# A change to a kernel

A Trainium2 kernel in raw Bass. Each change is traced through the code before it is run; then its result is given, and at the end why.

## The inputs

From the reference program:

~~~python
D_MODEL = 1024
BATCH = 1
SEQ = 256
DEPTH = 2
HEAD_DIM = 64
N_HEADS = D_MODEL // HEAD_DIM
SB_HEADS = N_HEADS // 4
DIL_HEADS = N_HEADS - SB_HEADS
DIL_PATTERNS = ((128, 1), (512, 4), (2048, 16))
DIL_GROUP_HEADS = DIL_HEADS // len(DIL_PATTERNS)
OUT_WIDTH = (SB_HEADS + DIL_GROUP_HEADS) * HEAD_DIM
BLOCK = 128
N_BUCKETS = 32
MAX_DISTANCE = 2048
D_FF = 2816
RWKV_HEAD = 64
RWKV_HEADS = D_MODEL // RWKV_HEAD
D_DECAY_LORA = 64
D_AAA_LORA = 64
D_GATE_LORA = 160
NORM_EPS = 1e-6
GN_EPS = 64e-5
NEG_INF = -1e30
N_EVEN = (DEPTH + 1) // 2
N_ODD = DEPTH // 2
GRID_W = 64
CTX_LEN = 256
Q_BLOCK = 128
ROPE_THETA = 10000.0
EPS = 1e-6
N_MOD = 6
N_BRANCH = 3
CONV_DIM = 512
CONV_WIDTH = 31
MLA_HEADS = 8
MLA_Q_RANK = 384
MLA_KV_RANK = 256
MLA_NOPE = 64
MLA_ROPE = 32
MLA_V = 64
MLA_QK = MLA_NOPE + MLA_ROPE
GQA_HEADS = 8
GQA_KV_HEADS = 2
GQA_HEAD_DIM = 64
GQA_GROUP = GQA_HEADS // GQA_KV_HEADS
FFN_CONV_WIDTH = 3
MLA_SCALE = MLA_QK ** -0.5
def setup_inputs(seed=0):
    out = dict(first_inputs(seed))
    for name, value in second_inputs(seed + 1).items():
        if name != "x":
            out[name + "_2"] = value
    return out
def setup_inputs(seed=0):
    import zlib
    import numpy as np
    out = dict(_drawn_inputs(seed))
    spreads = {}
    factors = {'attn_q_norm': 7.578,
     'attn_k_norm': 7.41,
     'rw_w1': 8.0,
     'rw_w2': 8.0,
     'rw_a1': 3.104,
     'rw_a2': 3.08,
     'rw_kk': 5.546,
     'rw_lnx_g': 2.925,
     'rw_lnx_b': 8.0,
     'ctx_2': 4.494,
     'b_mod_2': 5.698,
     'g_norm1_2': 8.0,
     'g_norm2_2': 3.517,
     'b_gate_2': 8.0,
     'conv_dw_b_2': 8.0,
     'conv_ln_g_2': 8.0,
     'conv_ln_b_2': 8.0,
     'g_q_a_2': 8.0,
     'w_q_b_2': 3.815,
     'g_kv_a_2': 8.0,
     'g_mla_q_2': 8.0,
     'g_mla_k_2': 8.0,
     'g_gqa_q_2': 8.0,
     'g_gqa_k_2': 8.0,
     'ffn_dw_b_2': 8.0}
    for name, (base, spread) in spreads.items():
        noise = np.random.default_rng([zlib.crc32(name.encode()), seed]).standard_normal(out[name].shape)
        drawn = base * np.exp(spread * noise) if base else spread * noise
        out[name] = __import__('jax').numpy.asarray(drawn.astype(out[name].dtype))
    for name, factor in factors.items():
        out[name] = (out[name] * factor).astype(out[name].dtype)
    return out
~~~

## The kernel

This version passes the check below. Parts that the changes do not touch are left out, as marked.

~~~python
from contextlib import ExitStack
import concourse.bass as bass
import concourse.mybir as mybir
import numpy as np
F32 = mybir.dt.float32
F32R = mybir.dt.float32r
BF16 = mybir.dt.bfloat16
ALU = mybir.AluOpType
ACT = mybir.ActivationFunctionType
AX_X = mybir.AxisListType.X
P = 128
D = 1024
KT = D // P
S = 256
NT = S // P
HD = 64
FF = 2816
FPAIRS = FF // 256
# ... lines 19 to 21 left out
SB_HEADS, DIL_HEADS, GROUP = 4, 12, 4
# ... lines 23 to 25 left out
CONV, TAPS = 512, 31
QR, KVR = 384, 256
MH, NOPE, ROPE, QK = 8, 64, 32, 96
GH, GKV = 8, 2
DEPTH = 2
ROPE_COLS = 2 * P + 4 * S
FTILES = 3 * FPAIRS
# ... lines 33 to 37 left out
RING = 3
# ... lines 39 to 61 left out
def dilated_valid(head, dist):
    group = head // GROUP
# ... lines 64 to 126 left out
STREAM_H_AT = 29440
# ... lines 128 to 159 left out
def build(nc, d, out, ffn_tiles, stream_tiles):
    tiles = d["weights"].shape[0]
    ctx = ExitStack()
    with ctx:
# ... lines 164 to 195 left out
        latent_parts = [parts("latent_high", 25088, 4, S), parts("latent_low", 26112, 4, S)]
        grouped_parts = [parts("grouped_high", 27264, 4, S), parts("grouped_low", 28288, 4, S)]
        conv_parts = [parts("conv_high", 20992, 4, S), parts("conv_low", 22016, 4, S)]
        branch_parts = [parts("branch_high", 27264, KT, S), parts("branch_low", STREAM_H_AT, KT, S)]
        ps = ctx.enter_context(nc.psum_tensor("ps", [P, 8, 512], F32))
# ... lines 201 to 203 left out
        def C(name, n=P):
            return const[:, CCOL[name]:CCOL[name] + n]
        def carve(at, *shape, parts=P):
            n = int(np.prod(shape))
            v = arena[0:parts, at:at + n]
            if len(shape) == 2:
                v = v.rearrange("p (a b) -> p a b", a=shape[0])
            if len(shape) == 3:
                v = v.rearrange("p (a b c) -> p a b c", a=shape[0], b=shape[1])
            return v
# ... lines 214 to 263 left out
        by_chunk = lambda v: v.rearrange("p m (c t) -> p (m c) t", c=NT)
# ... lines 265 to 267 left out
        T_first = [carve(16384 + 1024 * c, RW_HEADS, HD, parts=HD) for c in range(NT)]
        Tt = [carve(18432, RW_HEADS, P), spare[:, 0, :].rearrange("p (n t) -> p n t", n=RW_HEADS)]
        MATRICES = NT * RW_HEADS
# ... lines 271 to 299 left out
        rden = carve(10468, 2, 2)
        rope = carve(10472, ROPE_COLS)
        rot_m, rot_g = rope[0:QK, 0:QK], rope[:, P:2 * P]
        cos_m, sin_m, cos_g, sin_g = [rope[:, 2 * P + S * i:2 * P + S * (i + 1)] for i in range(4)]
        k_m = carve(11752, MH, 2 * S)
        k_g = carve(15848, 2 * S)
        v_m = carve(16360, 2 * NT, MH * HD)
        v_g = carve(18408, 2 * NT, P)
        gates = carve(18944, 24, S)
        q_m = carve(25088, MH, S)
        q_g = carve(27136, 4, S)
        qa = carve(28160, 3, S)
        kva = carve(28928, 2, S)
        branches = carve(5240, KT, S)
        glu = carve(2048, 4, S + TAPS - 1)
        glu_gate = carve(3192, 4, S)
        conv = carve(4216, 4, S)
        sq_g = carve(5240, 5, S)
        stds = carve(6520, 2, S)
# ... lines 319 to 327 stand in the diff
                   dict(i=2, x=cx, cond=1, layer=1, slot=0, rope=False, full=False, ready="c_ready", need=2),
                   dict(i=3, x=x[:], cond=0, layer=1, slot=S, rope=True, full=True, ready="x_ready", need=8)]
        NORMS = {0: 6, 1: 8, 2: 10, 3: 11}
        FULL = {0: 0, 1: 1, 3: 2}
        HEADS = MH + GH
        MM_STREAM, MM_KEYS = 43, 8
        mm_first = 8 + 27
# ... lines 335 to 346 left out
        mod_in = [sem(f"mod_loaded{i}") for i in range(2)]
        NAMES = """freed const_loaded x_loaded gate_scaled normed_high normed_low squares_added zero_set act_step dve_step pool_step
            sq_ready ss_ready std_ready h_ready x_ready gate_ready up_ready gate_used act_ready last_act down_done bank_done h_scaled
            mm_ready mm_evac proj_ready side_in bias_mm bias_row bias_out bias_ready flip_ready flip_used
            v_ready v_evac qk_sq qk_normed merged_high merged_low sb_z sb_abs sb_log sb_sp sb_neg sb_cum sb_arg sb_w sb_o merged_ready
            dl_s dl_max dl_e dl_p dl_t dl_pt dl_o out_done
            kept_h mix_ready rw_pow rw_decay rw_factor rw_factors rw_sq table_ss table_sqrt table_inverse table_spread rw_r_out rw_rk rw_side bonus_sum bonus_done
# ... lines 354 to 360 stand in the diff
        @block.sync
        def _(sp):
            sp.dma_start(x[:], d["x"].rearrange("p (k t) -> p k t", k=KT)).then_inc(s["x_loaded"], 16)
            sp.dma_start(vec[:], d["vec"]).then_inc(s["x_loaded"], 16)
            for t in range(2):
                sp.dma_start(ring[:, t, :], d["weights"][t]).then_inc(loaded[t], 16)
            sp.dma_start(const[:], d["const"]).then_inc(s["const_loaded"], 16)
            sp.dma_start(ring[:, 2, :], d["weights"][2]).then_inc(loaded[2], 16)
            def refill(first, count, sem, at, step):
                rounds = count // RING
                if rounds > 1:
                    with sp.Fori(0, rounds) as r:
                        for t in range(RING):
                            to = (first + t) % RING
                            sp.wait_ge(sem, at + step * t + r * (step * RING))
                            sp.dma_start(ring[:, to, :], d["weights"][bass.ds(first + RING + t + r * RING, 1)].rearrange("a p n -> (a p) n"))\
                              .then_inc(loaded[to], 16)
                for t in range(rounds * RING if rounds > 1 else 0, count):
                    to = (first + t) % RING
                    sp.wait_ge(sem, at + step * t)
                    sp.dma_start(ring[:, to, :], d["weights"][first + RING + t]).then_inc(loaded[to], 16)
# ... lines 382 to 385 left out
            def behind_halves(t):
                split = t["halves"]
                both = lambda tile: 2 * tile in split and 2 * tile + 1 in split
# ... lines 389 to 401 left out
                refill(t["tile"] + again, upto - again, s["half_low"], t["half"] + split.index(2 * again) + 2, 2)
# ... lines 403 to 417 left out
        def _(pool):
            nc.gpsimd.memset(zero_row[:], 0.0).then_inc(s["zero_set"], 1)
            def ffn(n):
                if n == 0:
                    pool.wait_ge(s["const_loaded"], 16)
                if n == MOD_FFNS - 1:
                    pool.wait_ge(s["y_ready"], 1)
                    pool.dma_start(cx.rearrange("p k t -> p (k t)"), d["ctx"]).then_inc(s["side_in"], 16)
                    pool.dma_start(rope, d["rope"]).then_inc(s["side_in"], 16)
                if n:
                    pool.wait_ge(s["x_ready"], (0, 2, 3, 5)[n] * QUARTERS)
                for c in range(2):
                    pool.dma_start(cond_row[c], d["cond"][:, c * D:(c + 1) * D].broadcast_to((P, D))).then_inc(s["cond_in"], 16)
# ... lines 431 to 477 left out
        def _(pe):
# ... lines 479 to 514 left out
            def ffn(n, h_need, ahead=None):
                base, t0, u0 = n * FPAIRS, ffn_tiles[n], n * FTILES
# ... lines 517 to 594 left out
                def down(t, i, buf, j, last=False):
                    pe.wait_ge(s["act_ready"], base + j + 1)
# ... lines 597 to 615 left out
                def pair(half, i, of):
                    t, j = 2 + 3 * half, 2 * i + half
                    bank = 2 * ((half + 1) % 2)
                    project(t, i, bank, of).then_inc(s["gate_ready"], 1)
                    if plain and half == 0 and isinstance(i, int):
                        pe.wait_ge(s["std_ready"], h_need)
                    project(t + 1, i, bank + 1, of).then_inc(s["up_ready"], 1)
# ... lines 623 to 726 left out
            def attention():
# ... lines 728 to 793 left out
                def scores(js):
                    for j in js:
                        if j >= 2:
                            pe.wait_ge(s["dl_pt"], j - 1)
                    for g in range(3):
                        for part in range(2):
                            for j in js:
                                at, r, hh = 1 + 3 * ((j + 1) % 2) + g, rows_of(j), GROUP * g + j
                                q, k = qk[r, 4 + hh // 2, :], qk[r, 10 + hh // 2, :]
                                if part == 0:
                                    pe.matmul(ps[:, at, 0:P], q[:, 0:P], k[:, 0:P], start=True, stop=True)
                                    continue
                                mm = pe.matmul(ps[:, at, P:SBW], q[:, P:S], k, start=True, stop=True)
                                if g == 2:
                                    mm.then_inc(s["dl_s"], 1)
# ... lines 809 to 1189 left out
            def latent_key_sums(t):
                pe.wait_ge(s["mk_sq"], t["i"] + 1)
# ... lines 1192 to 1194 left out
                mm.then_inc(s["mk_ss"], 1)
            def stream(t):
                i, full, slot = t["i"], t["full"], t["slot"]
                flat = lambda v: v.rearrange("p a b -> p (a b)")
# ... lines 1199 to 1224 left out
                if full:
                    def query_sums(at):
# ... lines 1227 to 1229 left out
                        elif at < 14:
                            b, tt = (at - 6) // 2, at % 2
                            to = 2 + 4 * b + tt
# ... lines 1233 to 1243 left out
                for p in range(MH // 4):
# ... lines 1245 to 1252 left out
                for k in range(2):
                    wv = w.take(4)
                    for tt in range(NT):
# ... lines 1256 to 1264 left out
                if full:
                    n = FULL[i]
                    pe.wait_ge(s["mq_sq"], n + 1)
                    def head_sums(at):
                        mm = pe.matmul(ps[:, 6, at:at + 1], halves_of(sq[0:QK, at // 2, :], at % 2), C("ones", 1)[0:QK], start=True, stop=True)
                        if at == 2 * MH - 1:
                            mm.then_inc(s["mq_ss"], 1)
                    split_one((0, 1), among=head_sums)
                    split_pairs(1)
                    pe.wait_ge(s["q_summed"], n + 1)
                latent_key_sums(t)
                gates_at()
                if t["rope"]:
                    r = 2 * t["layer"]
                    pe.wait_ge(s["mk_std"], i + 1)
                    for b in range(4):
                        mm = pe.matmul(ps[0:QK, 4 + b, :], rot_m, flat(q_m[0:QK, 2 * b:2 * b + 2, :]), start=True, stop=True)
                    mm.then_inc(s["rot_m_done"], 1)
                    gates_at()
                    pe.wait_ge(s["in_normed"], 2 * i + 2)
                    pe.wait_ge(s["rot_used"], r + 1)
                    for b in range(2):
                        pe.matmul(ps[:, 4 + b, :], rot_g, flat(q_g[:, 2 * b:2 * b + 2, :]), start=True, stop=True)
                    pe.matmul(ps[:, 6, 0:S], rot_g, k_g[:, slot:slot + S], start=True, stop=True).then_inc(s["rot_m_done"], 1)
                    gates_at()
                    pe.wait_ge(s["mk_normed"], i + 1)
                    pe.wait_ge(s["rot_used"], r + 2)
                    for b in range(4):
                        mm = pe.matmul(ps[0:QK, 4 + b, :], rot_m, k_m[0:QK, 2 * b:2 * b + 2, slot:slot + S], start=True, stop=True)
                    mm.then_inc(s["rot_m_done"], 1)
# ... lines 1295 to 1297 left out
                keys = slot + S
                base = HEADS * n
                def head(j):
                    if j < MH:
                        return q_m[0:QK, j, :], k_m[0:QK, j, 0:keys], j // 2, j % 2
                    b, half = (j - MH) // 2, (j - MH) % 2
                    r = slice(half * HD, (half + 1) * HD)
                    return q_g[r, b, :], k_g[r, 0:keys], b, half
                two_banks = lambda j: 2 * ((j + 2) % 3)
                def scores(j):
# ... lines 1308 to 1318 stand in the diff
                                              prob[:, j % 2, tt, c * P:(c + 1) * P], C("ident"))
                    mm.then_inc(s["at_t"], 1)
                def weigh(j, part):
                    pe.wait_ge(s["at_pt"], base + j + 2)
                    if j == MH // 2 and 0 in part:
                        pe.wait_ge(s["mm_evac"], mm_n[0])
                    if j == MH and 0 in part:
                        pe.wait_ge(s["part_high"], 8 * n + 1)
                    for c in part:
                        for i in (j, j + 1):
                            _, _, b, half = head(i)
                            o = ps[half * HD:(half + 1) * HD, 6 + b // 2, (b % 2) * S:(b % 2 + 1) * S]
                            v = v_m[:, c, i * HD:(i + 1) * HD] if i < MH else v_g[:, c, half * HD:(half + 1) * HD]
                            mm = pe.matmul(o, v, pT[i % 4][:, c, :], start=(c == 0), stop=(c == keys // P - 1), skip_group_check=True)
                            if c == keys // P - 1:
                                mm.then_inc(s["at_o"], 1)
                chunks = range(keys // P)
# ... lines 1336 to 1344 left out
                            mm_n[0] += 1
                pe.wait_ge(s["roped"], n + 1)
                scores(0)
                gate_blocks(0, 5)
                pe.wait_ge(s["mm_evac"], mm_n[0])
                scores(1)
                scores(2)
# ... lines 1352 to 1364 stand in the diff
                        pe.wait_ge(s["glu_in"], 4 * (n + 1))
                        for k in range(4):
                            mm = pe.matmul(ps[:, 4, 0:S], C("ones"), conv[:, k, :], start=(k == 0), stop=(k == 3))
                        mm.then_inc(s["glu_sum"], 1)
                    if behind == 2:
                        pe.wait_ge(s["glu_sq"], n + 1)
                        for k in range(4):
                            mm = pe.matmul(ps[:, 5, 0:S], C("ones"), sq[:, k, :], start=(k == 0), stop=(k == 3))
                        mm.then_inc(s["glu_ss"], 1)
                def branch(number, moving, behind=None):
                    pe.wait_ge(s["part_low"], 7 * n + number)
# ... lines 1376 to 1386 left out
                branch(1, latent_parts, behind=channel_sums)
                branch(2, grouped_parts)
# ... lines 1389 to 1397 left out
                pe.wait_ge(s["part_low"], 7 * n + 5)
# ... lines 1399 to 1403 left out
                for q in (2, 3):
                    pe.wait_ge(s["part_low"], 7 * n + 4 + q)
# ... lines 1406 to 1433 left out
        def _(actv):
# ... lines 1435 to 1445 left out
            def norm_root(n, bank, which):
                actv.wait_ge(s["ss_ready"], n + 1)
                a(std[:, which, 0:S], ps[:, bank, 0:S], ACT.Sqrt, bias=NORM_EPS, scale=1.0 / D).then_inc(s["std_ready"], 1)
# ... lines 1449 to 1461 left out
            def splitter(n):
                t0 = ffn_tiles[n]
                def high(t, i=0):
                    at, to = (t0 + t) % RING, (t0 + t) % 2
# ... lines 1466 to 1468 left out
                    for cols in (slice(0, TILE // 2), slice(TILE // 2, TILE)):
                        a(w_parts[:, to, 0, cols], ring[:, at, cols], ACT.Copy).then_inc(s["w_high"], 1)
# ... lines 1471 to 1474 left out
            def ffn(n, h_need, need, ahead=None):
                base = n * FPAIRS
# ... lines 1477 to 1493 left out
                def step(j, buf, i, t, tiles=3):
                    actv.wait_ge(s["gate_ready"], base + j + 1)
                    actv.wait_ge(s["act_ready"], base + j - 1)
# ... lines 1497 to 1524 left out
                if ahead:
                    actv.wait_ge(s["up_ready"], base + FPAIRS)
# ... lines 1527 to 1533 left out
            def high_halves(t, upto):
                while halves[0] < t["half"] + upto:
                    u = halves[0]
                    tile, half = divmod(t["halves"][u - t["half"]], 2)
                    tile += t["tile"]
                    actv.wait_ge(loaded[tile % RING], 16 * (tile // RING + 1))
                    if u >= 3:
                        actv.wait_ge(s["half_used"], u - 1)
                    a(half_parts[:, u % 3, 0, :], ring[:, tile % RING, half * HALF:(half + 1) * HALF], ACT.Copy).then_inc(s["half_high"], 1)
                    halves[0] += 1
            def attention():
# ... lines 1545 to 1548 left out
                def pair(p):
# ... lines 1550 to 1554 left out
                def root(i):
                    actv.wait_ge(s["table_ss"], i + 1)
                    a(qk_root[i], ps[0:ROOTS, 4, 0:S], ACT.Sqrt, bias=NORM_EPS, scale=1.0 / HD).then_inc(s["table_sqrt"], 1)
# ... lines 1558 to 1578 left out
                a(z_abs, ps[:, 4:8, 0:SBW], ACT.Abs, scale=SCALE).then_inc(s["sb_abs"], 1)
# ... lines 1580 to 1621 left out
            def rwkv(h_need):
# ... lines 1623 to 1638 left out
                def keys(p):
# ... lines 1640 to 1666 left out
                a(shrink, cum, ACT.Exp, scale=DECAY).then_inc(s["rw_decay"], 1)
# ... lines 1668 to 1773 left out
                a(head_root, ps[0:ROOTS, 4, 0:S], ACT.Sqrt, bias=GN_EPS, scale=1.0 / HD).then_inc(s["table_sqrt"], 1)
# ... lines 1775 to 1777 left out
            def conv_ffn(n, t):
                base, at = n * FPAIRS, (n - 4) * FPAIRS
                high, _ = splitter(n)
                def step(j, buf, i, t, first=False):
                    def side_out(side, need, done):
                        actv.wait_ge(s[need], base + j + 1)
# ... lines 1784 to 1790 left out
                    if not first:
                        actv.wait_ge(s["act_ready"], base + j - 1)
# ... lines 1793 to 1813 left out
                if ahead:
                    actv.wait_ge(s["up_ready"], base + FPAIRS)
# ... lines 1816 to 1820 left out
            def stream(t):
# ... lines 1822 to 1854 left out
                if i == 3:
                    actv.wait_ge(s["mk_normed"], 3)
# ... lines 1857 to 1859 left out
                a(v_g[:, slot // P:slot // P + NT, :], ps[:, mm_n[0] % 4, :].rearrange("p (m t) -> p m t", m=2)[:, :, 0:P], ACT.Copy)\
# ... lines 1861 to 1865 left out
                if full:
                    high_halves(t, 20)
                actv.wait_ge(s["in_ss"], i + 1)
                root = lambda dst, src, n: a(dst, src, ACT.Sqrt, bias=NORM_EPS, scale=1.0 / n)
                root(stds[:, 0, :], ps[:, 4, 0:S], KVR)
                root(stds[:, 1, :], ps[:, 7, 0:S], HD).then_inc(s["in_std"], 1)
                if not full:
                    high_halves(STREAMS[3], 1)
                    norm_root(NORMS[3], 5, 1)
                    high_halves(STREAMS[3], 2)
                if full:
                    evac(glu[:, 0:2, TAPS // 2:TAPS // 2 + S])
                    evac(glu[:, 2:4, TAPS // 2:TAPS // 2 + S])
                    for p in range(MH // 2):
                        evac(q_m[0:QK, 2 * p:2 * p + 2, :], rows=slice(0, QK), square=sq[0:QK, 2 * p:2 * p + 2, :],
                             squared="mq_sq" if p == MH // 2 - 1 else None, gain=V("g_mla_q", l)[0:QK])
                if full:
                    high_halves(t, 22)
                for p in range(MH // 4):
# ... lines 1885 to 1888 left out
                for tt in range(NT):
# ... lines 1890 to 1902 left out
                if full:
                    n = FULL[i]
                    high_halves(t, 24)
                    actv.wait_ge(s["mq_ss"], n + 1)
                actv.wait_ge(s["mm_evac"], mm_n[0])
                a(sq[0:QK], k_m[0:QK, :, slot:slot + S], ACT.Square).then_inc(s["mk_sq"], 1)
                if not full:
                    high_halves(STREAMS[3], 4)
                if full:
                    merge_gates(0, 2)
                    actv.wait_ge(s["q_summed"], n + 1)
                    a(q_scale, q_sum[:, 0:2 * HEADS], ACT.Sqrt)
                actv.wait_ge(s["in_normed"], 2 * i + 2)
                actv.wait_ge(s["mk_ss"], i + 1)
                root(std_flat, sums, QK).then_inc(s["mk_std"], 1)
                if full:
                    merge_gates(2, 9)
                    high_halves(t, 45)
                    actv.wait_ge(s["glu_gated"], n + 1)
                if not full:
# ... lines 1923 to 1936 stand in the diff
                    actv.wait_ge(s["at_t"], base + j + 1)
                    if j >= 4:
# ... lines 1939 to 1956 stand in the diff
                high_halves(t, 49)
                actv.wait_ge(s["glu_ss"], n + 1)
                root(std[:, 0, 0:S], ps[:, 5, 0:S], CONV).then_inc(s["glu_std"], 1)
                high_halves(t, 52)
                actv.wait_ge(s["glu_norm"], n + 1)
                for k in range(4):
                    link.mark(a(conv[:, k, :], conv[:, k, :], ACT.Silu, bias=V("conv_ln_b", 4 * l + k), scale=V("conv_ln_g", 4 * l + k)))
                link.wait()
                a(conv_parts[0][:], conv, ACT.Copy).then_inc(s["part_high"], 1)
                high_halves(t, 55)
                for p in range(4):
                    high_halves(t, min(56 + p, 58))
                    actv.wait_ge(s["branch_sum"], 4 * n + p + 1)
                    a(branch_parts[0][:, 2 * p:2 * p + 2, :], branches[:, 2 * p:2 * p + 2, :], ACT.Copy).then_inc(s["part_high"], 1)
                high_halves(t, 64)
# ... lines 1972 to 1979 left out
            high_halves(FIRST, 2)
# ... lines 1981 to 1993 left out
        def _(dve):
            link = Link(dve, s["dve_step"])
            tt, ts, stt = nc.vector.tensor_tensor, nc.vector.tensor_scalar, nc.vector.scalar_tensor_tensor
            def norm(n, src, gain):
                dve.wait_ge(s["std_ready"], n + 1)
                link(nc.vector.reciprocal(rstd[:, 0, 0:S], std[:, 0, 0:S]))
# ... lines 2000 to 2003 left out
            def splitter(n):
# ... lines 2005 to 2007 left out
                def low(t, i=0, halves=range(2)):
                    at, to = (t0 + t) % RING, (t0 + t) % 2
                    for half in halves:
                        cols = slice(half * TILE // 2, (half + 1) * TILE // 2)
                        dve.wait_ge(s["w_high"], 2 * (u0 + t) + half + 1 + 12 * i)
                        minus(w_parts[:, to, 1, cols], ring[:, at, cols], w_parts[:, to, 0, cols]).then_inc(s["w_low"], 1)
# ... lines 2014 to 2062 left out
            def ffn(n, h_need, then=None, ahead=None):
                base = n * FPAIRS
# ... lines 2065 to 2084 left out
                def scale_gate(j):
                    dve.wait_ge(s["gate_ready"], base + j + 1)
                    tt(halves_of(silu_g[:, j, :]), halves_of(ps[:, 2 * j, :]), inverse, ALU.mult).then_inc(s["gate_scaled"], 1)
                def scaled_activation(j):
                    dve.wait_ge(s["gate_used"], base + j + 1)
                    link(tt(halves_of(silu_g[:, j, :]), halves_of(silu_g[:, j, :]), inverse, ALU.mult))
                    dve.wait_ge(s["up_ready"], base + j + 1)
                    activation(j, j, silu_g[:, j, :], ps[:, 2 * j + 1, :], True)
                def step(j, buf, i, t, mod=False):
# ... lines 2094 to 2096 left out
                    dve.wait_ge(s["gate_used"], base + j + 1)
                    dve.wait_ge(s["up_ready"], base + j + 1)
# ... lines 2099 to 2154 left out
                for b in range(4):
# ... lines 2156 to 2159 left out
                    else:
                        dve.wait_ge(s["down_done"], base + FPAIRS)
# ... lines 2162 to 2190 left out
            def attention():
# ... lines 2192 to 2194 left out
                flat = lambda v: v.rearrange("p a b -> p (a b)")
# ... lines 2196 to 2210 left out
                def logits(j):
# ... lines 2212 to 2220 left out
                    ts(m, m, -1.0, None, ALU.mult).then_inc(s["dl_max"], 1)
                def shares(j):
                    L = logit[:, j % 2]
                    dve.wait_ge(s["dl_e"], j + 1)
                    link(nc.vector.reciprocal(den[:, j % 2], den[:, j % 2]))
                    ts(L[:, :, 0:P], L[:, :, 0:P], den[:, j % 2, 0:1], None, ALU.mult)
                    ts(L[:, :, P:SBW], L[:, :, P:SBW], den[:, j % 2, 1:2], None, ALU.mult).then_inc(s["dl_p"], 1)
# ... lines 2228 to 2282 left out
            def rwkv(mm0):
                flat = lambda v: v.rearrange("p a b -> p (a b)")
                wide = lambda name: C(name).unsqueeze(1).broadcast_to((P, 4, P))
                rows = [slice(0, HD), slice(HD, P)]
                pair = lambda v, p: flat(v[:, 2 * p:2 * p + 2, :])
# ... lines 2288 to 2336 left out
                tt(cum, cum, mid.unsqueeze(2).broadcast_to((P, 2 * KT, P + 1)), ALU.subtract).then_inc(s["rw_pow"], 1)
# ... lines 2338 to 2450 left out
                for p in range(4):
                    dve.wait_ge(s["gn_sum"], p + 1)
                    stt(out=pair(y, p), in0=ps[:, 4 + p, :], scalar=-1.0 / HD, in1=pair(y, p), op0=ALU.mult, op1=ALU.add).then_inc(s["gn_mean"], 1)
# ... lines 2454 to 2461 left out
                for p in range(4):
# ... lines 2463 to 2469 left out
                    tt(pair(y, p), pair(y, p), pair(rw_bonus, p), ALU.add).then_inc(s["y_ready"], 1)
# ... lines 2471 to 2487 left out
            def conv_ffn(n, t):
                base, at, l = n * FPAIRS, (n - 4) * FPAIRS, t["layer"]
# ... lines 2490 to 2494 left out
                def step(j, buf, i, t, first=False):
# ... lines 2496 to 2509 left out
                    dve.wait_ge(s["gate_used"], base + j + 1)
# ... lines 2511 to 2538 left out
                def last_step():
# ... lines 2540 to 2546 left out
                    dve.wait_ge(s["gate_used"], base + j + 1)
# ... lines 2548 to 2551 left out
                    for r in range(2):
# ... lines 2553 to 2559 left out
                        if r == 0:
                            dve.wait_ge(s["down_done"], base + j - 1)
# ... lines 2562 to 2568 left out
                for m in range(KT):
                    if m == KT - 2:
                        dve.wait_ge(s["down_done"], base + FPAIRS)
# ... lines 2572 to 2584 left out
            def open_ahead(t):
# ... lines 2586 to 2588 left out
                for q in range(QUARTERS):
                    ks = slice(2 * q, 2 * q + 2)
                    tt(h[:, ks, :], scaled_x[:, ks, :], rstd[:, 1:2, 0:S].broadcast_to((P, 2, S)), ALU.mult).then_inc(s["h_scaled"], 1)
                shifted_low(t["layer"], t["cond"], 0, stream_high, stream_low, "stream_h_high", t["i"] + 1, "stream_h_low")
                lows(t, 2)
            def stream(t, mm):
                i, full, slot, l = t["i"], t["full"], t["slot"], t["layer"]
                flat = lambda v: v.rearrange("p a b -> p (a b)")
# ... lines 2597 to 2606 left out
                scale = lambda v, g, r: stt(out=v, in0=v, scalar=g, in1=r, op0=ALU.mult, op1=ALU.mult)
# ... lines 2608 to 2614 left out
                scale(key, V("g_gqa_k", l), stds[:, 1, :]).then_inc(s["in_normed"], 1)
                qf, kf = flat(q_m[0:QK]), k_m[0:QK, :, slot:slot + S]
                def depthwise_conv(blocks, taps=range(TAPS)):
                    for tap in taps:
                        for b in blocks:
                            wt, src = V("conv_w", (TAPS * l + tap) * 4 + b), glu[:, b, tap:tap + S]
                            if tap == 0:
                                link.mark(ts(conv[:, b, :], src, wt, V("conv_b", 4 * l + b), ALU.mult, ALU.add))
                                continue
                            dve.wait_ge(link.sem, link.n - len(blocks) + 1 + (blocks.index(b) if tap == TAPS - 1 else 0))
                            ins = stt(out=conv[:, b, :], in0=src, scalar=wt, in1=conv[:, b, :], op0=ALU.mult, op1=ALU.add)
                            if tap == TAPS - 1:
                                ins.then_inc(s["glu_in"], 1)
                            else:
                                link.mark(ins)
                if full:
# ... lines 2631 to 2638 left out
                    depthwise_conv((0, 1, 2), range(18, 19))
                    dve.wait_ge(s["mq_ss"], n + 1)
                    by_head = lambda v: v.rearrange("p (j t) -> p j t", t=NT)
                    tt(by_head(q_sum[:, 0:2 * MH]), by_head(ps[:, 6, 0:2 * MH]), rank.unsqueeze(1).broadcast_to((P, MH, NT)), ALU.add)\
                        .then_inc(s["q_summed"], 1)
                    for tap in range(19, 23):
                        lows(t, tap + 4)
                        depthwise_conv((0, 1, 2), range(tap, tap + 1))
                if not full:
                    lows(STREAMS[i + 1], 4)
                dve.wait_ge(s["mk_std"], i + 1)
                def key_reciprocals(heads):
                    for j in heads:
                        link.mark(nc.vector.reciprocal(std_m[0:QK, j, :], std_m[0:QK, j, :]))
# ... lines 2653 to 2656 left out
                def scale_keys():
                    link.wait()
                    scale(kf, V("g_mla_k", l)[0:QK], std_m[0:QK]).then_inc(s["mk_normed"], 1)
                if full:
                    link.mark(nc.vector.reciprocal(q_scale, q_scale))
                if not t["rope"]:
                    key_reciprocals(range(MH))
# ... lines 2664 to 2666 left out
                    for tap in range(23, TAPS):
                        depthwise_conv((0, 1, 2), range(tap, tap + 1))
                        lows(t, tap + 12)
                else:
                    over = lambda v, parts, n: v[0:parts].unsqueeze(1).broadcast_to((parts, n, S))
                    fold = lambda v: v.rearrange("p b (m t) -> p (b m) t", m=2)
                    key_reciprocals(range(4))
                    dve.wait_ge(s["rot_m_done"], 3 * l + 1)
                    tt(sq[0:QK], fold(ps[0:QK, 4:8, :]), over(sin_m, QK, MH), ALU.mult).then_inc(s["rot_used"], 1)
                    key_reciprocals(range(4, MH))
                    scale_keys()
                    lows(t, 35)
                    link(tt(q_m[0:QK], q_m[0:QK], over(cos_m, QK, MH), ALU.mult))
                    lows(t, 36)
                    dve.wait_ge(s["rot_m_done"], 3 * l + 2)
                    link.mark(tt(sq_g[:, 0:4, :], fold(ps[:, 4:6, :]), over(sin_g, P, 4), ALU.mult))
                    tt(sq_g[:, 4, :], ps[:, 6, 0:S], sin_g, ALU.mult).then_inc(s["rot_used"], 1)
                    lows(t, 37)
                    dve.wait_ge(s["rot_used"], 2 * l + 1)
                    link(tt(qf, qf, flat(sq[0:QK]), ALU.add))
# ... lines 2687 to 2690 left out
                    dve.wait_ge(s["rot_m_done"], 3 * l + 3)
                    link.mark(tt(sq[0:QK], fold(ps[0:QK, 4:8, :]), over(sin_m, QK, MH), ALU.mult))
                    lows(t, 40)
                    dve.wait_ge(s["mk_normed"], i + 1)
                    link(tt(kf, kf, over(cos_m, QK, MH), ALU.mult))
                    lows(t, 41)
                    dve.wait_ge(s["rot_used"], 2 * l + 2)
                    tt(flat(q_g), flat(q_g), flat(sq_g[:, 0:4, :]), ALU.add)
                    tt(key, key, sq_g[:, 4, :], ALU.add)
                    lows(t, 42)
                    tt(kf, kf, sq[0:QK], ALU.add)
                nc.vector.memset(rden, 0.0).then_inc(s["roped"], 1)
                lows(t, 44)
# ... lines 2704 to 2710 stand in the diff
                def low_part(number, into, whole, ms=slice(0, 4)):
# ... lines 2712 to 2749 stand in the diff
                        at = mm + 31 + 4 * at_b + p
                        dve.wait_ge(s["mm_ready"], at + 1)
                        g, o = flat(gates[:, 8 * b + 2 * p:8 * b + 2 * p + 2, :]), flat(branches[:, 2 * p:2 * p + 2, :])
                        if at_b == 0:
                            tt(o, ps[:, at % 4, :], g, ALU.mult).then_inc(s["mm_evac"], 1)
                        else:
                            tt(g, ps[:, at % 4, :], g, ALU.mult).then_inc(s["mm_evac"], 1)
# ... lines 2757 to 2762 left out
                        if at_b == 2 and p:
                            low_part(3 + p, branch_parts, branches, pair_of(p - 1))
                        if at_b == 1 and p == 1:
                            low_part(3, conv_parts, conv)
                        if at_b == 0 and p == 3:
                            dve.wait_ge(s["glu_std"], n + 1)
                            link(nc.vector.reciprocal(rstd[:, 0, 0:S], std[:, 0, 0:S]))
                            tt(conv, conv, rstd[:, 0, 0:S].unsqueeze(1).broadcast_to((P, 4, S)), ALU.mult).then_inc(s["glu_norm"], 1)
                        if at_b < 2 or p < 3:
                            lows(t, 48 + 4 * at_b + p)
                low_part(7, branch_parts, branches, pair_of(3))
                nc.vector.memset(rden, 0.0).then_inc(s["merged_ready"], 1)
# ... lines 2775 to 2811 left out
def stream_blocks(a, l, full):
    cuts, at = {}, 0
    for name, width in (("value", CONV), ("gate", CONV), ("qa", QR), ("kva", KVR), ("kr", ROPE), ("gq", GH * HD), ("gk", GKV * HD),
# ... lines 2815 to 2822 left out
    keys = [blocks_of(kv_b[:, :, :NOPE].reshape(KVR, -1)), blocks_of(kv_b[:, :, NOPE:].reshape(KVR, -1), "k")]
# ... lines 2824 to 2905 left out
~~~

## The check

Each version is built for the chip and then run in the instruction-level simulator with its race detector on. The run must end, and the outputs must be finite and agree with the reference within bounds. A version can fail by a data race, a semaphore race, a deadlock, NaN or inf, wrong values, a read of memory that it has not written, or a refusal by the build. The simulator fills memory that was never written with NaN and refuses most reads of bytes that still belong to an earlier tile.

## Change 1, to the kernel above

~~~diff
--- before.py
+++ after.py
@@ -319,9 +319,11 @@
         q_sum = carve(8312, 2 * (MH + GH) + 2)
         q_scale = carve(8312 + 2 * (MH + GH) + 2, 2 * (MH + GH))
         std_m = carve(6264, MH, S)
+        den_of = carve(8312, MH + GH, NT)
         prob = carve(5240, 2, 2, 512)
         pT = [carve(7288, 2 * NT, S), glu_gate, carve(0, 2 * NT, S), carve(1024, 2 * NT, S)]
-        latent_sum = carve(STREAM_H_AT, 4, S)
+        weighed = carve(STREAM_H_AT, 4, S)
+        shared = weighed.rearrange("p b s -> p (b s)").rearrange("p (t i d) -> p t i d", t=NT, i=MH)
         attended = ps[:, 6:8, :].rearrange("p b (m t) -> p (b m) t", m=2)
         STREAMS = [dict(i=0, x=cx, cond=1, layer=0, slot=0, rope=False, full=True, ready="c_ready", need=0),
                    dict(i=1, x=x[:], cond=0, layer=0, slot=S, rope=True, full=True, ready="x_ready", need=6),
@@ -354,7 +356,7 @@
             bonus_biased rw_turned rw_v_turned rwA rwA_copied rwA_masked rw_ab diag_kept small_done small_zero small_spread top_B top_Bs top_C top_T rw_x rw_xs rw_u rw_us rw_y rw_s rw_ys rw_ys2 rw_s0
             gn_sum gn_mean gn_sq bonus_gated y_ready
             c_ready cond_in cond_ready mod_used mod_done w_high w_low h_high h_low half_high half_low half_used stream_h_high stream_h_low up_used conv_done silu_ready in_sq in_ss in_std in_normed glu_gated glu_in glu_sum glu_sq glu_ss glu_std glu_norm part_high part_low branch_sum
-            mq_sq mq_ss q_summed mk_sq mk_ss mk_std mk_normed rot_m_done rot_used roped at_s at_max at_e at_p at_t at_pt at_o""".split()
+            mq_sq mq_ss q_summed mk_sq mk_ss mk_std mk_normed rot_m_done rot_used roped at_s at_max at_e at_norm at_t at_pt at_o""".split()
         sems = {n: sem(n) for n in NAMES}
         s = sems
         block = ctx.enter_context(nc.Block())
@@ -1308,11 +1310,21 @@
                     q, k, _, _ = head(j)
                     if j >= 3:
                         pe.wait_ge(s["at_pt"], base + j - 2)
+                    if j == MH + 3:
+                        pe.wait_ge(s["at_norm"], 5 * n + 2)
                     for tt in range(NT):
                         mm = pe.matmul(ps[:, two_banks(j) + tt, 0:keys], q[:, tt * P:(tt + 1) * P], k, start=True, stop=True)
                     mm.then_inc(s["at_s"], 1)
+                def shares(group, pair):
+                    pe.wait_ge(s["at_norm"], 5 * n + 2 * group + 1)
+                    pe.wait_ge(s["at_pt"], base + (MH + 1, HEADS - 2)[group])
+                    for tt in range(NT):
+                        for b in range(4):
+                            to = (b % 2) * S + tt * P
+                            mm = pe.transpose(ps[:, pair + b // 2, to:to + P], flat(shared[:, tt, 2 * b:2 * b + 2, :]), C("ident"))
+                    mm.then_inc(s["at_s"], 1)
                 def turn(j):
-                    pe.wait_ge(s["at_p"], base + j + 1)
+                    pe.wait_ge(s["at_e"], base + j + 1)
                     for c in range(keys // P):
                         for tt in range(NT):
                             mm = pe.transpose(ps[:, two_banks(j) + c // 2, (c % 2) * S + tt * P:(c % 2) * S + (tt + 1) * P],
@@ -1352,13 +1364,16 @@
                 gate_blocks(5, 10)
                 for j in range(HEADS):
                     turn(j)
+                    if j and j + 2 < HEADS:
+                        scores(j + 2)
                     first = j - j % 2 - 2
                     if first >= 0:
                         weigh(first, parts_of[j % 2])
                     else:
                         gate_blocks(10 + 3 * j, 13 + 3 * j)
-                    if j + 3 < HEADS:
-                        scores(j + 3)
+                    if j == MH:
+                        shares(0, two_banks(j))
+                shares(1, two_banks(HEADS))
                 weigh(HEADS - 2, chunks)
                 def channel_sums(behind):
                     if behind == 0:
@@ -1923,14 +1938,19 @@
                     return
                 keys, base = slot + S, HEADS * n
                 two_banks = lambda j: 2 * ((j + 2) % 3)
+                def spread_shares(group, pair):
+                    actv.wait_ge(s["at_s"], 18 * n + (12, 18)[group])
+                    a(weighed, ps[:, pair:pair + 2, :].rearrange("p b (m t) -> p (b m) t", m=2), ACT.Copy).then_inc(s["at_norm"], 1)
                 def exponentials(j):
                     actv.wait_ge(s["at_max"], base + j + 1)
                     if j >= 2:
                         actv.wait_ge(s["at_t"], base + j - 1)
                     for tt in range(NT):
                         ins = a(prob[:, j % 2, tt, 0:keys], ps[:, two_banks(j) + tt, 0:keys], ACT.Exp, bias=nmax[:, j % 4, tt:tt + 1],
-                                scale=q_scale[:, 2 * j + tt:2 * j + tt + 1], accum_out=rden[:, j % 2, tt:tt + 1])
+                                scale=q_scale[:, 2 * j + tt:2 * j + tt + 1], accum_out=den_of[:, j, tt:tt + 1])
                     ins.then_inc(s["at_e"], 1)
+                    if j == MH + 1:
+                        spread_shares(0, two_banks(MH))
                 exponentials(0)
                 exponentials(1)
                 for j in range(HEADS):
@@ -1939,18 +1959,17 @@
                         actv.wait_ge(s["at_o"], base + j - 3)
                     a(pT[j % 4][:, 0:keys // P, :], ps[:, two_banks(j):two_banks(j) + keys // S, :].rearrange("p b (c t) -> p (b c) t", c=2), ACT.Copy)\
                         .then_inc(s["at_pt"], 1)
-                    if j == MH + 1:
-                        actv.wait_ge(s["at_o"], base + MH)
-                        a(latent_sum, attended, ACT.Copy).then_inc(s["part_high"], 1)
                     if j == MH + 3:
                         actv.wait_ge(s["part_high"], 8 * n + 1)
-                        a(latent_parts[0][:], latent_sum, ACT.Copy).then_inc(s["part_high"], 1)
+                        a(latent_parts[0][:], weighed, ACT.Copy).then_inc(s["part_high"], 1)
                     if j + 2 < HEADS:
                         exponentials(j + 2)
                     if j == 1:
                         keep_last_gates()
-                actv.wait_ge(s["at_o"], base + HEADS)
-                a(grouped_parts[0][:], attended, ACT.Copy).then_inc(s["part_high"], 1)
+                actv.wait_ge(s["part_low"], 7 * n + 1)
+                spread_shares(1, two_banks(HEADS))
+                actv.wait_ge(s["at_norm"], 5 * n + 5)
+                a(grouped_parts[0][:], weighed, ACT.Copy).then_inc(s["part_high"], 1)
                 high_halves(t, 48)
                 actv.wait_ge(s["mm_evac"], t["mm"] + 31)
                 a(gates[:, 22:24, :], gates[:, 22:24, :], ACT.Sigmoid)
@@ -2704,7 +2723,7 @@
                 keys, base = slot + S, HEADS * n
                 two_banks = lambda j: 2 * ((j + 2) % 3)
                 def row_max(j):
-                    dve.wait_ge(s["at_s"], base + j + 1)
+                    dve.wait_ge(s["at_s"], 18 * n + j + (j >= MH + 3) + 1)
                     m = nmax[:, j % 4, :]
                     link(nc.vector.tensor_reduce(m, ps[:, two_banks(j):two_banks(j) + 2, 0:keys], AX_X, ALU.max))
                     stt(out=m, in0=m, scalar=-1.0, in1=q_scale[:, 2 * j:2 * j + 2], op0=ALU.mult, op1=ALU.mult).then_inc(s["at_max"], 1)
@@ -2712,38 +2731,47 @@
                     dve.wait_ge(s["part_high"], 8 * n + 1 + number)
                     stt(out=into[1][:, ms, :], in0=whole[:, ms, :], scalar=1.0, in1=into[0][:, ms, :], op0=ALU.mult, op1=ALU.subtract)\
                         .then_inc(s["part_low"], 1)
+                def inverse_sums(group):
+                    dve.wait_ge(s["at_e"], base + MH * group + MH)
+                    of = den_of[:, MH * group:MH * group + MH, :].rearrange("p i t -> p t i").unsqueeze(3)
+                    nc.vector.reciprocal(shared, of.broadcast_to((P, NT, MH, HD))).then_inc(s["at_norm"], 1)
+                def weighed_heads(group):
+                    dve.wait_ge(s["at_o"], base + MH * group + MH)
+                    dve.wait_ge(s["at_norm"], 5 * n + 2 * group + 2)
+                    tt(weighed, attended, weighed, ALU.mult).then_inc(s[("part_high", "at_norm")[group]], 1)
                 depthwise_conv((3,), range(4))
                 row_max(0)
                 lows(t, 45)
                 row_max(1)
                 for j in range(HEADS):
-                    dve.wait_ge(s["at_e"], base + j + 1)
-                    link(nc.vector.reciprocal(rden[:, j % 2, :], rden[:, j % 2, :]))
-                    for q in range(NT):
-                        ins = ts(prob[:, j % 2, q, 0:keys], prob[:, j % 2, q, 0:keys], rden[:, j % 2, q:q + 1], None, ALU.mult)
-                    ins.then_inc(s["at_p"], 1)
                     if j + 2 < HEADS:
                         row_max(j + 2)
                     if j == 3:
                         lows(t, 46)
+                    if j == MH - 1:
+                        inverse_sums(0)
+                    if j == MH + 1:
+                        weighed_heads(0)
+                    if j == HEADS - 2:
+                        low_part(1, latent_parts, weighed)
                     if t["rope"] and j < MH:
                         depthwise_conv((0, 1, 2), range(23 + j, 24 + j))
                         if j != 3:
                             depthwise_conv((3,), range(4 + j - (j > 3), 5 + j - (j > 3)))
                     elif t["rope"] and j < HEADS - 3:
-                        depthwise_conv((3,), range(11 + 3 * (j - MH), 14 + 3 * (j - MH)))
-                    elif not t["rope"] and j != 3 and j < HEADS - 3:
-                        depthwise_conv((3,), range(4 + 2 * (j - (j > 3)), 6 + 2 * (j - (j > 3))))
-                low_part(1, latent_parts, latent_sum)
-                depthwise_conv((3,), range(26 if t["rope"] else 28, TAPS))
+                        depthwise_conv((3,), range(11 + 4 * (j - MH), 15 + 4 * (j - MH)))
+                    elif not t["rope"] and j != 3 and j < HEADS - 2:
+                        depthwise_conv((3,), range(4 + 2 * (j - (j > 3)), TAPS if j == HEADS - 3 else 6 + 2 * (j - (j > 3))))
+                inverse_sums(1)
                 lows(t, 47)
+                weighed_heads(1)
                 dve.wait_ge(s["glu_sum"], n + 1)
                 for b in range(4):
                     link.mark(stt(out=conv[:, b, :], in0=ps[:, 4, 0:S], scalar=-1.0 / CONV, in1=conv[:, b, :], op0=ALU.mult, op1=ALU.add))
                 link.wait()
                 tt(flat(sq[:, 0:4, :]), flat(conv), flat(conv), ALU.mult).then_inc(s["glu_sq"], 1)
                 lows(t, 48)
-                low_part(2, grouped_parts, attended)
+                low_part(2, grouped_parts, weighed)
                 pair_of = lambda p: slice(2 * p, 2 * p + 2)
                 for at_b, b in enumerate((1, 2, 0)):
                     for p in range(4):
~~~

### Trace

1. The hunks, in order.
   - Carves: `den_of = carve(8312, MH + GH, NT)` is new, over columns 8312 to 8343. `latent_sum` becomes `weighed`, at 29440 to 30463, with a second view `shared` as [P, 2, 8, 64].
   - Names: `at_p` goes, `at_norm` comes.
   - PE: `scores` gets an `at_norm` wait at j = 11. A new `shares(group, pair)` transposes `shared` into two banks and increments `at_s`. `turn` waits on `at_e`.
   - PE loop: `scores(j + 2)` moves directly behind `turn(j)`, `shares(0, two_banks(j))` stands at j = 8, and `shares(1, ...)` follows the loop.
   - ACT: new `spread_shares`; `accum_out` goes to `den_of`; `spread_shares(0, ...)` sits inside `exponentials` at j = 9. The `latent_sum` copy is removed, and the tail copies `weighed`.
   - DVE: `row_max` counts `at_s` with 18 per stream. The per-head normalization is removed. `inverse_sums` and `weighed_heads` are new, and the convolution taps are redistributed.

2. Does `den_of` damage `q_sum`? `q_sum` covers 8312 to 8345 and `q_scale` starts at 8346, so `den_of` lies wholly inside `q_sum`. ACT reads `q_sum` in `a(q_scale, q_sum[:, 0:2 * HEADS], ACT.Sqrt)`, earlier on ACT's own queue than any `exponentials`. Writes of `den_of` follow many waits later, for example `at_max`, which depends through DVE on `q_scale`. No printed line reads `q_sum` afterwards, so the overlap is sound.

3. Is the layout of the spread factors right? `shared` holds, per query partition, [t][i][d]. `shared[:, tt, 2 * b:2 * b + 2, :]` is [128, 2, 64], which `flat` makes [128, 128]. Its transpose puts head 2b on partitions 0 to 63, head 2b+1 on 64 to 127, and the queries at columns `(b % 2) * S + tt * P` of bank `pair + b // 2`. `weigh` writes `ps[half * HD:..., 6 + b // 2, (b % 2) * S:...]`, which is the same arrangement. The final product has one PSUM input (`attended`) and one SBUF input, as the Trainium skill's PSUM page requires of VectorE. The values match.

4. Do the counts agree with the waits? `at_norm` per full stream: `inverse_sums(0)` 1, `spread_shares(0)` 2, `inverse_sums(1)` 3, `spread_shares(1)` 4, `weighed_heads(1)` 5. The waits ask 1 and 3 in `shares`, 2 and 4 in `weighed_heads`, 5 in the tail, and 2 in `scores(11)`. `part_high` still gets its first increment, now from `weighed_heads(0)`, so `weigh(8)`, which waits for `8 * n + 1`, still sees the attended banks freed. `at_s`: scores 0 to 10 give 11, `shares(0)` the 12th, scores 11 to 15 give 13 to 17, `shares(1)` the 18th. `row_max(11)` asks 18n + 11 + 1 + 1 = 13. The numbers are consistent.

5. Do the banks collide? `two_banks(j)` gives 4, 0, 2, 4, ... for j = 0, 1, 2, 3, so `two_banks(8)` = 2 and `two_banks(11)` = 2. Banks 2 and 3 hold head 8's scores, then its transposes from `turn(8)`, until ACT copies `pT` for j = 8. `shares(0)` therefore waits `at_pt` for `base + MH + 1` = base + 9, meaning copies 0 to 8 are complete. `scores(11)` waits for `at_norm` 5n + 2, the end of the spread. For group 1, `two_banks(16)` = 0, last used by head 13, and the wait of base + 14 is right. The bank protection holds, but it ties `shares(0)` to copy 8.

6. Can copy 8 happen before ACT waits for `shares(0)`? ACT's order: `exponentials(0)`, `exponentials(1)`, then for each j: wait `at_t` base + j + 1; copy `pT[j % 4]` and increment `at_pt`; `exponentials(j + 2)`.
   - First trip, j = 0: copy 0, `at_pt` = base + 1, then `exponentials(2)`.
   - Trip j = 6: copy 6, `at_pt` = base + 7, `exponentials(8)`, `at_e` = base + 9.
   - Trip j = 7: `turn(7)` gives `at_t` base + 8; copy 7 brings `at_pt` to base + 8; then `exponentials(9)`. Its two Exp instructions issue, `at_e` becomes base + 10, and `if j == MH + 1` holds because j inside `exponentials` is 9.
   - `spread_shares(0, two_banks(MH))` then executes `actv.wait_ge(s["at_s"], 18 * n + 12)`.
   
   Copy 8 belongs to trip j = 8, behind this wait on the same queue.

7. Can PE deliver the 12th `at_s` with `at_pt` at base + 8? At PE's j = 8: `turn(8)` waits `at_e` base + 9, met. `scores(10)` waits `at_pt` base + 8, met, and brings `at_s` to 18n + 11. `first` = 6, so `weigh(6, parts_of[0])` waits `at_pt` base + 8, met. Then `shares(0, 2)` waits `at_norm` 5n + 1. DVE at j = 7 runs `row_max(9)` and then `inverse_sums(0)`, whose `at_e` wait of base + 8 is met, so this wait clears too. The next wait is `at_pt` ≥ base + 9, while the count is base + 8. PE stops there.

8. Might another increment release either side? `at_s` is raised only by `scores` and `shares` on PE; the next `scores`, `scores(11)`, stands in PE's trip j = 9, behind the blocked `shares(0)`. `at_pt` is raised by the ACT copy alone, once per trip; `scores` (j − 2) and `weigh` (j + 2) both count exactly one per head, from base = 16n. No printed line adds one. DVE touches neither semaphore and itself halts soon: `row_max(11)` at j = 9 asks `at_s` 13, and `weighed_heads(0)` asks `at_o` base + 8 and `at_norm` 2. So ACT waits for PE's `shares(0)`, and PE waits for ACT's copy 8, with no timing escaping the cycle. It occurs in the first full stream, n = 0.

9. The remaining places, briefly. `weighed` lies at STREAM_H_AT, where the stream's h seems to sit. `inverse_sums(0)` waits `at_e` base + 8; `exponentials(7)` waits `at_t` base + 6, so `turn(5)` is done, behind the last `gate_blocks(13, 16)` on PE, whose matmuls complete in program order. The convolution of block 3 covers each tap once: with rope, 0 to 3, 4 to 10, then five groups of four up to 30; without rope, steps of two with the last trip taking 28 to 30. Dropping `at_p` leaves `prob` ordered by `at_e` to PE and by `at_t` back to ACT. `spread_shares(1)` is after the loop, with copy 13 already issued, so group 1 has no such cycle.

10. Weighing: data layout, counts, banks and taps close. The one fault is certain on every schedule: in ACT's trip 7, `spread_shares(0)` stands ahead of the copy that PE's `shares(0)` requires. The forecast is a hang in the attention of the first full stream, before any output is complete.

Verdict before the run: it deadlocks (chance of passing: 3 in 100).

### Result

The version deadlocked.

~~~text
DeadlockException: Deadlock detected!
simulate(): machine quiescent with 38 timeline(s) still parked — deadlock:
  core 0 I-15251: parked on SemWait { wait: SyncWait { sync_type: semaphore, id: 249, ant_name: Some("at_s"), wait_mode: sem_ge_imm, wait_value: Some(12), wait_reg: None }, receive_overhead_ns: 8 }
  core 0 I-18940: parked on SemWait { wait: SyncWait { sync_type: semaphore, id: 249, ant_name: Some("at_s"), wait_mode: sem_ge_imm, wait_value: Some(13), wait_reg: None }, receive_overhead_ns: 7 }
  core 0 I-22132: parked on SemWait { wait: SyncWait { sync_type: semaphore, id: 218, ant_name: Some("half_low"), wait_mode: sem_ge_reg, wait_value: None, wait_reg: Some("SP_tmp_383") }, receive_overhead_ns: 0 }
  core 0 I-7343: parked on SemWait { wait: SyncWait { sync_type: semaphore, id: 254, ant_name: Some("at_pt"), wait_mode: sem_ge_imm, wait_value: Some(9), wait_reg: None }, receive_overhead_ns: 29 }
[cut]
~~~

## Trying a fix

Steps 5 to 8 found it: ACT parks on `at_s` 12, PE on `at_pt` 9, DVE on `at_s` 13. The spread must follow copy 8, so it moves to `exponentials(10)`. Two tail orders in group 1 are also closed, both likely faults resting on left-out lines.

~~~diff
--- before.py
+++ after.py
@@ -1376,4 +1376,5 @@
                 shares(1, two_banks(HEADS))
                 weigh(HEADS - 2, chunks)
+                pe.wait_ge(s["at_norm"], 5 * n + 4)
                 def channel_sums(behind):
                     if behind == 0:
@@ -1950,5 +1951,5 @@
                                 scale=q_scale[:, 2 * j + tt:2 * j + tt + 1], accum_out=den_of[:, j, tt:tt + 1])
                     ins.then_inc(s["at_e"], 1)
-                    if j == MH + 1:
+                    if j == MH + 2:
                         spread_shares(0, two_banks(MH))
                 exponentials(0)
@@ -2764,6 +2765,6 @@
                         depthwise_conv((3,), range(4 + 2 * (j - (j > 3)), TAPS if j == HEADS - 3 else 6 + 2 * (j - (j > 3))))
                 inverse_sums(1)
+                weighed_heads(1)
                 lows(t, 47)
-                weighed_heads(1)
                 dve.wait_ge(s["glu_sum"], n + 1)
                 for b in range(4):
~~~

Copy 8 now precedes the spread; `exponentials(10)` needs only `scores(10)` and `turn(8)`, both before `shares(0)`. The new PE wait keeps `branch(1)` off banks 0 and 1 until ACT has read them; it follows the last `weigh`, so nothing it needs stands behind it. `lows(t, 47)` no longer precedes `at_norm` 5, for which ACT waits before `high_halves(t, 48)`. No count changes. Left-out waits and the unrun tail are the remaining risk. Chance of passing: 80 in 100.

The patched version failed with a data race.

~~~text
RaceCondition: Single-core race (core 0)
WRITE(arena) without proper synchronization with prior op READ(arena) which is DVE instruction #1526, but this WRITE is only synchronized with DVE instructions through #1524.
Prior Instruction I-18988 : DVE TensorScalarPtr wait:S[part_high]>=2 out=[dt.float32r@latent_low_57_set:[[1024, 128], [1, 1024]]] in=[dt.float32@arena_set+29440:[[31488, 128], [1, 1024]], 1, dt.float32r@latent_high_56_set:[[1024, 128], [1, 1024]]] op0=AluOpType.mult reverse0=False op1=AluOpType.subtract reverse1=False apply_transpose=False is_tensor_scalar_addr=False is_scalar_tensor_tensor=True is_tensor_tensor_scan=False negate_second_output=False  update:S[part_low]++1
[cut]
~~~

### A second try, on top of the first

The first try's deadlock is gone: this run reaches `low_part(1, latent_parts, weighed)`. A race it hid now shows. DVE #1526 reads `weighed` at 29440 and raises `part_low`. The cut message does not name the write; it is likely `inverse_sums(1)`, which fills `shared`, the same columns, and waits only for `at_e`. That is raised by `exponentials(15)`, which needs `row_max(15)` of trip 13, ahead of the read in trip 14. The last synchronized instruction, #1524, is likely tap 29, for which tap 30 waits. ACT's spread is covered by its own `part_low` wait. The change put this read and write of one buffer on DVE with no completion wait between. The repair must supply that wait: `part_low` at 7n + 1, just before the write, where only the reuse is held.

~~~diff
--- before.py
+++ after.py
@@ -2764,4 +2764,5 @@
                     elif not t["rope"] and j != 3 and j < HEADS - 2:
                         depthwise_conv((3,), range(4 + 2 * (j - (j > 3)), TAPS if j == HEADS - 3 else 6 + 2 * (j - (j > 3))))
+                dve.wait_ge(s["part_low"], 7 * n + 1)
                 inverse_sums(1)
                 weighed_heads(1)
~~~

`low_part(1)` raises `part_low` to 7n + 1 when its read is complete, so the wait orders the write behind it. It cannot block for good: the increment stands earlier on DVE's queue and needs only `part_high` 8n + 2. The next increment, from `low_part(2)`, comes after the wait. The later writes of `branch_low` are ordered through PE's `branch(2)`. What remains is a further race in the tail or in a later stream. Chance of passing: 80 in 100.

The patched version passed the check.

The pass confirms the whole set: no cycle, and the DVE race closed by the wait on `part_low`. That wait gives up no part of the change. The tail hunks were guesses at left-out lines, and no run tested either alone; the PE wait gives up overlap of `branch(1)` with ACT's read. "needs only `scores(10)` and `turn(8)`" is false: `exponentials(10)` also waits for `at_max` from `row_max(10)`. The patched version was not run on a chip.

## Why change 1 failed

The rule of the first fault comes from the code: a queue stopped at a wait cannot reach its own later increment. Before the change, ACT's copy of `latent_sum` stood in trip 9 behind copy 9, and its `at_o` wait needed no later copy: the products read copies 0 to 7, and `scores(11)`, ahead of the last of them on PE's queue, waited for copy 8. So it closed no cycle. The Trainium skill's PSUM page calls ScalarE's queue a strict FIFO, so a chip should hang too, though no chip run is shown.

The second rule comes from the race message: the detector does not take DVE's queue order as proof that an earlier read is complete; a wait or an explicit drain must cover that read. Before the change `latent_sum` was filled once per stream, by ACT, and the second group was taken from `attended`. Filling the one buffer again for group 1 created the reuse. A wait for `part_low` 7n + 1 ahead of `inverse_sums(1)` covers the read in `low_part(1)`. ACT's own wait for that count, before `spread_shares(1)`, holds back only ACT's write; it does not order DVE's write in `inverse_sums(1)` behind the read.

The trace in hindsight. Steps 6 and 7 decided the first fault, and the result bears out their counts.

Step 8 is false in "DVE touches neither semaphore": `row_max` waits on `at_s`, as the same sentence then says; DVE raises neither.

Step 10's "The one fault" is false. Step 9 ended group 1 with the absence of a cycle and did not ask whether DVE's read of `weighed` in `low_part(1)` is complete when `inverse_sums(1)` overwrites it. The second run reported the race on that read, and the patched version waits for it.

Step 10's "banks and taps close" goes further for the banks than step 5 tested: after `shares(1)` in banks 0 and 1, the `branch` matmuls, evacuated from `ps[:, at % 4, :]`, were not traced against ACT's read. Part of `branch` is left out, so a race there is likely but not shown; the patched version waits for `at_norm` 5n + 4 on PE. ACT's tail also waits for `at_norm` 5n + 5 ahead of `high_halves(t, 48)`, while DVE raised it behind `lows(t, 47)`. The body of `lows` is left out, so a second cycle is possible but not shown; the patched version puts `weighed_heads(1)` first. Step 9's "seems to sit" for the data at `STREAM_H_AT` is a guess.

To carry over. When a wait is placed inside a helper called ahead, such as `exponentials(j + 2)`, find the loop trip that calls it, and check that whatever raises the awaited semaphore needs no increment that the same queue issues later. When compute fills one buffer again for a second group, find a wait or an explicit drain that covers its last read, even where read and write share a queue.
